# A change to a kernel

A Trainium2 kernel in raw Bass for eight cores. Each change is traced through the code before it is run; then its result is given, and at the end why.

## The reference

~~~python
import jax, jax.numpy as jnp
from jax import lax
import numpy as np
D_MODEL = 1024
BATCH = 8
SEQ = 8192
DEPTH = 1
DEC_BATCH = 32
DEC_SEQ = 2048
PAST_LEN = 128
MIX_WIDTH = D_MODEL
W_A = MIX_WIDTH // 2
W_B = MIX_WIDTH - W_A
HEAD_DIM = 64
N_HEADS_A = W_A // HEAD_DIM
N_HEADS_B = W_B // HEAD_DIM
CONV_A = 3
CONV_B = 31
RMS_EPS = 1e-6
LN_EPS = 1e-5
IN_COLS = 4 * W_A + 3 * W_B
SPLITS = (W_A, 2 * W_A, 3 * W_A, 4 * W_A, 4 * W_A + W_B, 4 * W_A + 2 * W_B)
kernel_name = "hybrid_gated_conv_conformer_encoder"
def rmsnorm(x, g):
    xf = x.astype(jnp.float32)
    y = xf * lax.rsqrt(jnp.mean(xf * xf, axis=-1, keepdims=True) + RMS_EPS)
    return (y * g.astype(jnp.float32)).astype(x.dtype)
def dwconv(x, w):
    k = w.shape[0]
    pad = k // 2
    return lax.conv_general_dilated(
        x, w[:, None, :].astype(x.dtype), window_strides=(1,), padding=[(pad, pad)],
        dimension_numbers=("NWC", "WIO", "NWC"), feature_group_count=x.shape[-1])
def head_layernorm(x, g, b):
    bsz, L, _ = x.shape
    xf = x.astype(jnp.float32).reshape(bsz, L, N_HEADS_B, HEAD_DIM)
    mu = jnp.mean(xf, axis=-1, keepdims=True)
    var = jnp.mean(jnp.square(xf - mu), axis=-1, keepdims=True)
    y = ((xf - mu) * lax.rsqrt(var + LN_EPS)).reshape(bsz, L, W_B)
    return (y * g.astype(jnp.float32) + b.astype(jnp.float32)).astype(x.dtype)
def mixer_layer(x, c, norm_g, w_ada, b_ada, w_in, conv_a_w, conv_b_w, conv_b_b, ln_g, ln_b, w_out):
    mod = jax.nn.silu(c) @ w_ada + b_ada
    shift, scale, gate = jnp.split(mod, 3, axis=-1)
    h = rmsnorm(x, norm_g) * (1.0 + scale[:, None, :]) + shift[:, None, :]
    p = h @ w_in
    a_in, a_b, a_c, a_z, b_v, b_g, b_z = jnp.split(p, SPLITS, axis=-1)
    y_a = a_b * dwconv(a_c * a_in, conv_a_w) * jax.nn.silu(a_z)
    u = b_v * jax.nn.sigmoid(b_g)
    u = dwconv(u, conv_b_w) + conv_b_b
    y_b = jax.nn.silu(head_layernorm(u, ln_g, ln_b)) * jax.nn.silu(b_z)
    y = jnp.concatenate([y_a, y_b], axis=-1) @ w_out
    return x + gate[:, None, :] * y
def run_trunk(x, c, norm_g, w_ada, b_ada, w_in, conv_a_w, conv_b_w, conv_b_b, ln_g, ln_b, w_out, final_g):
    for l in range(DEPTH):
        x = mixer_layer(x, c, norm_g[l], w_ada[l], b_ada[l], w_in[l], conv_a_w[l],
                        conv_b_w[l], conv_b_b[l], ln_g[l], ln_b[l], w_out[l])
    return rmsnorm(x, final_g)
def setup_inputs(seed: int = 0) -> dict:
    key = jax.random.key(seed)
    ks = jax.random.split(key, 16)
    f32 = jnp.float32
    D = D_MODEL
    x_prompt = jax.random.normal(ks[0], (BATCH, SEQ, D), f32)
    x_sample = jax.random.normal(ks[1], (DEC_BATCH, DEC_SEQ, D), f32)
    c_prompt = jax.random.normal(ks[2], (BATCH, D), f32)
    c_sample = jax.random.normal(ks[3], (DEC_BATCH, D), f32)
    norm_g = 1.0 + 0.02 * jax.random.normal(ks[4], (DEPTH, D), f32)
    w_ada = jax.random.normal(ks[5], (DEPTH, D, 3 * D), f32) * (D ** -0.5)
    b_ada = 0.02 * jax.random.normal(ks[6], (DEPTH, 3 * D), f32)
    w_in = jax.random.normal(ks[7], (DEPTH, D, IN_COLS), f32) * (D ** -0.5)
    conv_a_w = jax.random.normal(ks[8], (DEPTH, CONV_A, W_A), f32) * (CONV_A ** -0.5)
    conv_b_w = jax.random.normal(ks[9], (DEPTH, CONV_B, W_B), f32) * (CONV_B ** -0.5)
    conv_b_b = 0.02 * jax.random.normal(ks[10], (DEPTH, W_B), f32)
    ln_g = 1.0 + 0.02 * jax.random.normal(ks[11], (DEPTH, W_B), f32)
    ln_b = 0.02 * jax.random.normal(ks[12], (DEPTH, W_B), f32)
    w_out = jax.random.normal(ks[13], (DEPTH, MIX_WIDTH, D), f32) * (MIX_WIDTH ** -0.5)
    final_g = 1.0 + 0.02 * jax.random.normal(ks[14], (D,), f32)
    return {"x_prompt": x_prompt, "x_sample": x_sample, "c_prompt": c_prompt, "c_sample": c_sample,
            "norm_g": norm_g, "w_ada": w_ada, "b_ada": b_ada, "w_in": w_in,
            "conv_a_w": conv_a_w, "conv_b_w": conv_b_w, "conv_b_b": conv_b_b,
            "ln_g": ln_g, "ln_b": ln_b, "w_out": w_out, "final_g": final_g}
def reference(x_prompt, x_sample, c_prompt, c_sample, norm_g, w_ada, b_ada, w_in,
              conv_a_w, conv_b_w, conv_b_b, ln_g, ln_b, w_out, final_g):
    y_prompt = run_trunk(x_prompt, c_prompt, norm_g, w_ada, b_ada, w_in, conv_a_w,
                         conv_b_w, conv_b_b, ln_g, ln_b, w_out, final_g)
    y_sample = run_trunk(x_sample, c_sample, norm_g, w_ada, b_ada, w_in, conv_a_w,
                         conv_b_w, conv_b_b, ln_g, ln_b, w_out, final_g)
    return (y_prompt, y_sample)
~~~

## The kernel

This version passes the check below. Parts that the changes do not touch are left out, as marked.

~~~python
import contextlib
import numpy as np
import concourse.bass as bass
import concourse.mybir as mybir
from concourse.bass_utils import run_bass_kernel_spmd
F32 = mybir.dt.float32
BF16 = mybir.dt.bfloat16
AF = mybir.ActivationFunctionType
ALU = mybir.AluOpType
D = 1024
NT = 512
WA_ = 512
# ... lines 13 to 19 left out
PH = 8
MT = 1024
SH = 5
class Tracker:
# ... lines 24 to 39 left out
    def _sem(self, key):
        if key not in self.sems:
            self.nsem += 1
            self.sems[key] = self.stack.enter_context(self.nc.semaphore("sm%d" % self.nsem))
            self.count[key] = 0
        return self.sems[key]
    def _need(self, eng, evs):
# ... lines 47 to 53 left out
        for k, v in need.items():
            if self.waited[eng].get(k, 0) >= v:
                continue
            self.waited[eng][k] = v
            sem = self.sems[k]
            self.streams[eng].append(lambda e, sem=sem, v=v: e.wait_ge(sem, v))
    def _deps(self, eng, reads, writes):
# ... lines 61 to 73 left out
    def op(self, eng, fn, reads=(), writes=(), signal=True):
        self._touch(reads, writes)
        self._need(eng, self._deps(eng, reads, writes))
        self.pending[eng].append((tuple(reads), tuple(writes)))
        if signal:
            self.count[eng] += 1
            v = self.count[eng]
            sem = self.sems[eng]
            self.streams[eng].append(lambda e, fn=fn, sem=sem: fn(e).then_inc(sem, 1))
            ev = (eng, v)
            for rs, ws in self.pending[eng]:
# ... lines 85 to 89 left out
            self.pending[eng] = []
        else:
            self.streams[eng].append(lambda e, fn=fn: fn(e))
    def dma(self, eng, fn, reads=(), writes=(), semkey=None):
        self._touch(reads, writes)
        self._sem(semkey)
        self._need(eng, self._deps(eng, reads, writes))
# ... lines 97 to 99 left out
        self.streams[eng].append(lambda e, fn=fn, sem=sem: fn(e).then_inc(sem, 16))
# ... lines 101 to 117 left out
class Ring:
# ... lines 119 to 129 left out
    def unpin(self, key):
        self.pinned.discard(key[1])
def build_nc(seq_tiles=SEQ_TILES):
    nseq = len(seq_tiles)
    ntiles = sum(seq_tiles)
    nmac = ntiles // 2
    mac_seq, mac_first, mac_last, mac_halo = [], [], [], []
    nb = 0
    for s, n in enumerate(seq_tiles):
        for t in range(n // 2):
# ... lines 140 to 144 left out
            else:
                mac_halo.append(nb)
                nb += 1
    HC = 16 * nb
    nc = bass.Bass("TRN2", target_bir_lowering=False)
    x_d = nc.dram_tensor("x", [ntiles * NT, D], F32, kind="ExternalInput").ap()
    cT_d = nc.dram_tensor("cT", [D, nseq], F32, kind="ExternalInput").ap()
    ng_d = nc.dram_tensor("ngT", [128, 8], F32, kind="ExternalInput").ap()
    wada_d = nc.dram_tensor("w_ada", [D, 3 * D], F32, kind="ExternalInput").ap()
    badaT_d = nc.dram_tensor("b_adaT", [128, 24], F32, kind="ExternalInput").ap()
    bgate_d = nc.dram_tensor("b_gate", [nseq, D], F32, kind="ExternalInput").ap()
    win_d = nc.dram_tensor("w_in", [D, INC], F32, kind="ExternalInput").ap()
    ca_d = nc.dram_tensor("caT", [128, 4 * KA], F32, kind="ExternalInput").ap()
    wt_d = nc.dram_tensor("wtap", [128, 32 * SH * PH], F32, kind="ExternalInput").ap()
    cbb_d = nc.dram_tensor("cbb", [1, 512], F32, kind="ExternalInput").ap()
    lng_d = nc.dram_tensor("lngT", [128, 4], F32, kind="ExternalInput").ap()
    lnb_d = nc.dram_tensor("lnbT", [128, 4], F32, kind="ExternalInput").ap()
    wout_d = nc.dram_tensor("w_out", [D, D], F32, kind="ExternalInput").ap()
    fg_d = nc.dram_tensor("fg", [1, D], F32, kind="ExternalInput").ap()
    y_d = nc.dram_tensor("y", [ntiles * NT, D], F32, kind="ExternalOutput").ap()
    gate_d = nc.dram_tensor("gate_scratch", [nseq, D], F32).ap()
    u_d = nc.dram_tensor("u_scratch", [2, 512, PH, 128], BF16).ap()
    uh_d = nc.dram_tensor("uh_scratch", [512, PH, 2 * max(nb, 1)], BF16).ap()
# ... lines 168 to 171 left out
    with contextlib.ExitStack() as st:
# ... lines 173 to 181 left out
        VH = sb("VH", [128, 32, 2 * max(nb, 1)], BF16)
# ... lines 183 to 185 left out
        t1H = sb("t1H", [128, 4, max(nb, 1)], BF16)
# ... lines 187 to 189 left out
        BR = Ring("br", [sb("br%d" % i, [128, PH, 128], BF16) for i in range(2)], T)
# ... lines 191 to 251 left out
        def win_round(n, eng="gpsimd"):
            blk, kh = win_order[n]
            st_, keys = win_st[n % 3]
            T.op(eng, lambda e: e.tensor_copy(out=w_in_sb[:, 4 * kh:4 * kh + 4, blk * NT:(blk + 1) * NT], in_=st_.rearrange("p (k c) -> p k c", k=4)),
                 reads=keys, writes=[("w_in", blk, kh)])
        wo_st = {}
        def wo_load(n):
# ... lines 259 to 262 left out
        def wo_mul(n, eng="gpsimd"):
            kc, c = divmod(n, 4)
            w, wkey = wo_st.pop(n)
            T.op(eng, lambda e: e.tensor_tensor(out=w_out_sb[:, kc, c * 256:(c + 1) * 256], in0=w[:], in1=gate_bc[:, c * 256:(c + 1) * 256], op=ALU.mult),
                 reads=[wkey, "gate_bc"], writes=[("w_out", kc, c)])
            WS.unpin(wkey)
        wob = scT[:].rearrange("p k s -> p (k s)").bitcast(BF16)
        def wg_mul(n):
# ... lines 271 to 274 left out
            WS.unpin(wkey)
# ... lines 276 to 278 left out
        def wg_steps(s):
            steps = [lambda: load_gate(s)] + [lambda n=n: wo_load(n) for n in range(3)]
            for n in range(32):
                steps.append(lambda n=n: wg_mul(n))
                steps.append(lambda n=n: wg_store(s, n))
                steps.append(lambda n=n: wo_load(n + 3) if n + 3 < 32 else None)
# ... lines 285 to 291 left out
        def a_load(i, subs=range(4), after=()):
            m, q = divmod(i, 2)
            for sub in subs:
                xbuf, xkey = XB.next(pin=True)
                T.dma("sync", lambda e, xbuf=xbuf, r=4 * q + sub: e.dma_start(out=xbuf[:, 0:D], in_=x_v[m, r]),
                      reads=list(after), writes=[xkey], semkey=("xl", xkey[1]))
                a_bufs[sub] = (xbuf, xkey)
# ... lines 299 to 306 left out
        def a_scale(xbuf, xkey, dst, dkey, c, np_=128, eng="scalar"):
            if eng == "scalar":
# ... lines 309 to 314 left out
            XB.unpin(xkey)
# ... lines 316 to 318 left out
        def xbar(i, sub):
            hT = hTb[i % 2]
            T.dma("sync", lambda e: e.dma_start_transpose(out=hT[:, :, sub * 128:(sub + 1) * 128], in_=xs[:, sub, 0:D]),
                  reads=[("xs", sub)], writes=[("hTs", i % 2, sub)], semkey=("xt", i % 2, sub))
        def h_mod(i, kc, eng="scalar"):
            hT, s = hTb[i % 2], mac_seq[i // 2]
            r, w = [("hTs", i % 2, sub) for sub in range(4)] + ["gsT", "shT"], [("hT", i % 2, kc)]
            if eng == "scalar":
# ... lines 327 to 331 left out
        def turn_tile(i):
            hT, s = hTb[i % 2], mac_seq[i // 2]
            for kc in range(8):
                pb, pkey = PB.next()
                pt = pb[:].bitcast(BF16)
                for sub in range(4):
                    pe_transpose(xs[:, sub, kc * 128:(kc + 1) * 128], ("xs", sub), 128, pt, pkey, sub * 128, sub == 3)
# ... lines 339 to 346 left out
        a_load(0)
        for sub in range(4):
            xbuf, xkey = a_bufs[sub]
            c = a_square(xbuf, [xkey], xs[:, sub, 0:D + 1], ("xs", sub))
            a_scale(xbuf, xkey, xs[:, sub, 0:D], ("xs", sub), c, eng="gpsimd")
        mbank, mbkey = PB.next(pin=True)
        for kc in range(8):
# ... lines 354 to 367 left out
            if kc >= 4:
                for k2 in (2 * kc - 8, 2 * kc - 7):
                    pb, pkey = PB.next()
                    pt = pb[:].bitcast(BF16)
                    for sub in range(4):
                        pe_transpose(xs[:, sub, k2 * 128:(k2 + 1) * 128], ("xs", sub), 128, pt, pkey, sub * 128, sub == 3)
# ... lines 374 to 379 left out
        PB.unpin(mbkey)
# ... lines 381 to 393 left out
        TP.unpin(mkey)
        TP.unpin(ifkey)
# ... lines 396 to 404 left out
        a_load(1)
# ... lines 406 to 410 left out
        def halo_load():
            for c0 in range(0, nb, 8):
                xbuf, xkey = XB.next(pin=True)
                nrow = 16 * min(8, nb - c0)
                xn, xnkey = XN.next(pin=True)
                bs = [(m, b) for m, b in enumerate(mac_halo) if b is not None and c0 <= b < c0 + 8]
# ... lines 417 to 426 left out
        def halo_turn():
            for k2 in range(8):
                pb, pkey = PB.next()
                pt = pb[:].bitcast(BF16)
                for n, (c0, nrow, xbuf, xkey, xnf, xnkey, keys) in enumerate(hal):
# ... lines 432 to 434 left out
            for c0, nrow, xbuf, xkey, xnf, xnkey, keys in hal:
                XN.unpin(xnkey)
            segs = {}
            for m, b in enumerate(mac_halo):
# ... lines 439 to 449 left out
        wc_stage = [(w[:], [("wc", n)]) for n, w in enumerate(WC.bufs)]
# ... lines 451 to 461 left out
        def wc_build(h, eng):
            w, keys = wc_stage[h] if h < 5 else wc_stage[h - 5]
            T.op(eng, lambda e: e.tensor_tensor(
                out=w.rearrange("p (a c) -> p a c", c=16), in0=taps(h).unsqueeze(2).to_broadcast([128, 160, 16]),
                in1=mask[:].unsqueeze(1).to_broadcast([128, 160, 16]), op=ALU.mult), reads=(gbkeys if h < 5 else [wt2[1]]) + ["mask"], writes=keys)
            wc_slot[h] = (w, keys, None)
# ... lines 468 to 475 left out
        def gate_load(kc, after=()):
            gate_st[kc] = mod_load(kc, 2, pin=True, after=after)
        def gate_piece(kc):
            if kc == 0:
                gate_st["bank"] = PB.next(pin=True)
                gate_st["bias"] = TP.next(pin=True)
                bb, bk = gate_st["bias"]
                for q in range(4):
                    T.dma("sync", lambda e, q=q: e.dma_start(out=bb[32 * q:32 * q + nseq, 0:256], in_=bgate_d[:, q * 256:(q + 1) * 256]),
                          writes=[(bk, q)] + ([bk] if q == 0 else []), semkey=("gb", q))
            bank, bkey = gate_st["bank"]
            xbuf, xkey = gate_st[kc]
            for q in range(4):
                T.op("tensor", lambda e, q=q: e.matmul(
                    bank[32 * q:32 * q + 32, 0:256], lhsT=scT[:, kc, :], rhs=xbuf[:, q * 256:(q + 1) * 256],
                    start=(kc == 0), stop=(kc == 7), tile_position=(0, 32 * q)),
                    reads=["scT", xkey], writes=[bkey], signal=(q == 3))
            XB.unpin(xkey)
            if kc == 7:
                bb, bk = gate_st["bias"]
                for q in range(4):
                    T.op("vector", lambda e, q=q: e.tensor_tensor(out=bb[32 * q:32 * q + nseq, 0:256], in0=bank[32 * q:32 * q + nseq, 0:256],
                                                                  in1=bb[32 * q:32 * q + nseq, 0:256], op=ALU.add),
                         reads=[bkey, bk, (bk, q)], writes=[(bk, q)])
                    T.dma("sync", lambda e, q=q: e.dma_start(out=gate_d[:, q * 256:(q + 1) * 256], in_=bb[32 * q:32 * q + nseq, 0:256]),
                          reads=[bk, (bk, q)], writes=[("gate_d", q)], semkey=("st_gate", q))
                TP.unpin(bk)
                PB.unpin(bkey)
        def load_gate(s):
            T.dma("sync", lambda e: e.dma_start(out=gate_bc[:], in_=gate_d[s:s + 1, :].partition_broadcast(128)),
                  reads=[("gate_d", q) for q in range(4)], writes=["gate_bc"], semkey="ld_gate")
        def mm1(i, col0, n=NT):
# ... lines 508 to 516 left out
            for kc in range(8):
                T.op("tensor", lambda e, bank=bank, kc=kc: e.matmul(bank[:, 0:n], lhsT=w_in_sb[:, kc, col0:col0 + 128], rhs=hT[:, kc, 0:n],
                                                                    start=(kc == 0), stop=(kc == 7)),
                     reads=[("w_in", blk, kc // 4), ("hT", i % 2, kc)] + ([("hTs", i % 2, sub) for sub in range(4)] if kc == 7 else []),
# ... lines 521 to 541 left out
        KIND = {"glu": (5, 4, AF.Tanh, 0.5), "a1": (0, 2, AF.Copy, 1.0), "a2": (3, 1, AF.Silu, 1.0)}
        def second(kind, i, j, t, tkey, bank, bkey):
            if kind == "glu":
                u_mul(j, t, tkey, bank, bkey)
            elif kind == "a1":
# ... lines 547 to 550 left out
        def pair_half(kind, i, j, h):
            ba, bb_, func, scale = KIND[kind]
            bank, bkey = mm1(i, (bb_ if h else ba) * NT + j * 128)
            if h == 0:
                t, tkey = half[kind] = TP.next(pin=True)
                act_to(t, tkey, bank, bkey, func, scale)
            else:
                t, tkey = half.pop(kind)
                second(kind, i, j, t, tkey, bank, bkey)
                TP.unpin(tkey)
        def pair(kind, i, j):
            pair_half(kind, i, j, 0)
            pair_half(kind, i, j, 1)
        def pair_all(kind, i, mid=None):
            ba, bb_, func, scale = KIND[kind]
# ... lines 566 to 573 left out
            for j in range(4):
                bank, bkey = mm1(i, bb_ * NT + j * 128)
                t, tkey = held[j]
                second(kind, i, j, t, tkey, bank, bkey)
                TP.unpin(tkey)
        def halo_pair(kind, j):
            ba, bb_, func, scale = KIND[kind]
            if True:
                bank, bkey = mm1(None, ba * NT + j * 128, HC)
                t, tkey = TP.next()
                act_to(t, tkey, bank, bkey, func, scale, HC)
                bank2, bkey2 = mm1(None, bb_ * NT + j * 128, HC)
                if kind == "glu":
                    uh, uhkey = halo_u
                    T.op("vector", lambda e, j=j, t=t, bank2=bank2: e.scalar_tensor_tensor(
                        out=uh[:, j * HC:(j + 1) * HC].rearrange("p (s n) -> p n s", s=PH), in0=t[:, 0:HC].rearrange("p (n s) -> p n s", s=PH),
                        scalar=1.0, in1=bank2[:, 0:HC].rearrange("p (n s) -> p n s", s=PH), op0=ALU.add, op1=ALU.mult),
                        reads=[tkey, bkey2], writes=[(uhkey, j)] + ([uhkey] if j == 0 else []))
                    T.dma("sync", lambda e, j=j: e.dma_start(out=uh_d[j * 128:(j + 1) * 128],
                                                             in_=uh[:, j * HC:(j + 1) * HC].rearrange("p (s n) -> p s n", s=PH)),
                          reads=[uhkey, (uhkey, j)], writes=[("uhd", j)], semkey=("uh", j))
                else:
                    T.op("vector", lambda e, j=j, t=t, bank2=bank2: e.tensor_tensor(
                        out=t1H[:, j, :], in0=bank2[:, 0:HC].rearrange("p (b t) -> p b t", t=16)[:, :, 0],
                        in1=t[:, 0:HC].rearrange("p (b t) -> p b t", t=16)[:, :, 0], op=ALU.mult),
                        reads=[tkey, bkey2], writes=["t1H"])
        def halo_back():
            for j in range(4):
                T.dma("sync", lambda e, j=j: e.dma_start(out=VH[:, 8 * j:8 * j + 8, :],
                                                         in_=uh_d[j * 128:(j + 1) * 128].rearrange("(g c) s n -> (c s) g n", c=16)),
                      reads=[("uhd", j)], writes=[("VH", j)], semkey=("vh", j))
# ... lines 605 to 609 left out
        def v_left(m):
            if mac_first[m]:
                T.op("gpsimd", lambda e: e.memset(V[:, :, 0:2], 0.0), writes=["Vl"])
            else:
                T.op("gpsimd", lambda e: e.tensor_copy(out=V[:, :, 0:2], in_=V[:, :, 128:130]), reads=[("V", j) for j in range(4)], writes=["Vl"])
        def v_right(m):
            b = mac_halo[m]
            if b is None:
                T.op("gpsimd", lambda e: e.memset(V[:, :, 130:132], 0.0), writes=["Vr"])
            else:
                T.op("gpsimd", lambda e: e.tensor_copy(out=V[:, :, 130:132], in_=VH[:, :, 2 * b:2 * b + 2]), reads=[("VH", j) for j in range(4)], writes=["Vr"])
# ... lines 621 to 635 left out
        def conv(m, h):
# ... lines 637 to 645 left out
            if wkey is not None:
                WC.unpin(wkey)
# ... lines 648 to 658 left out
            def evac():
# ... lines 660 to 665 left out
                PB.unpin(bkey)
# ... lines 667 to 674 left out
            def var():
                T.op("vector", lambda e: e.reduce_sum(out=ls[:, 2, :], in_=sqb[0][:].rearrange("p (r c) -> p r c", r=PH), axis=mybir.AxisListType.X),
                     reads=[sqb[1], lskey], writes=[lskey])
                SQ.unpin(sqb[1])
            def scale():
# ... lines 680 to 690 left out
                TP.unpin(ob[1])
                LS.unpin(lskey)
            steps = [evac, lambda: (mean(), centre()) and None, square, var, scale]
            if h % 2 == 1:
                got = []
                def turn():
                    if len(BR.pinned) == len(BR.bufs):
                        return False
                    got.extend(BR.next(pin=True))
# ... lines 700 to 703 left out
                    XN.unpin(xnkey)
                    return None
                tts = {}
                def swish(q):
                    def f():
# ... lines 709 to 716 left out
                        if q == 1:
                            BR.unpin(brkey)
                        return None
                    return f
                def gated(q):
                    def f():
# ... lines 723 to 727 left out
                        TP.unpin(ttkey)
# ... lines 729 to 758 left out
        def conv_a(m, q, j, eng="vector"):
            box = []
            tr = [("t1", j, q), "t1h0" if q == 0 else "t1h1", "caT"]
            tv = t1[:, j, q].rearrange("p r n -> p (r n)")
            def tap0():
                if spare(TP) < 2:
                    return False
                box.extend(TP.next(pin=True))
                acc, akey = box
                T.op(eng, lambda e: e.tensor_scalar(out=acc, in0=tv[:, 0:NT], scalar1=caT[:, j * KA:j * KA + 1], scalar2=None, op0=ALU.mult),
                     reads=tr, writes=[akey])
            def tap(k):
                acc, akey = box
                T.op(eng, lambda e, k=k: e.scalar_tensor_tensor(out=acc, in0=tv[:, k * 128:k * 128 + NT],
                                                                     scalar=caT[:, j * KA + k:j * KA + k + 1],
                                                                     in1=acc, op0=ALU.mult, op1=ALU.add),
                     reads=tr + [akey], writes=[akey])
            def gate():
                acc, akey = box
                gv, gkey = gated_rows(0, m, q, j)
                T.op(eng, lambda e: e.tensor_tensor(out=gv, in0=acc, in1=gv, op=ALU.mult),
                     reads=[akey, gkey], writes=[gkey])
                ready.add((0, m, q, j))
                TP.unpin(akey)
            lnq.append([tap0, lambda: tap(1), lambda: tap(2), gate])
        d_bufs = {}
        def d_load(m, q, sub):
            xbuf, xkey = XB.next(pin=True)
            T.dma("sync", lambda e: e.dma_start(out=xbuf[:, 0:D], in_=x_v[m, 4 * q + sub]), writes=[xkey], semkey=("xl", xkey[1]))
            d_bufs[(m, q, sub)] = (xbuf, xkey)
        fin = []
        def d_group(m, q, n):
            sub, h = divmod(n, 2)
            r = 4 * q + sub
            bank, bkey = PB.next()
            for kc in range(8):
                assert (kc // 4, m, q, kc % 4) in ready
                gv, gkey = gated_rows(kc // 4, m, q, kc % 4)
                T.op("tensor", lambda e, kc=kc, gv=gv: e.matmul(
                    bank[:], lhsT=gv[:, sub * 128:(sub + 1) * 128], rhs=w_out_sb[:, kc, h * NT:(h + 1) * NT],
                    start=(kc == 0), stop=(kc == 7)),
                    reads=[gkey, ("w_out", kc, 2 * h), ("w_out", kc, 2 * h + 1)], writes=[bkey], signal=(kc == 7))
            tick()
            xbuf, xkey = d_bufs[(m, q, sub)]
            T.op("vector", lambda e: e.tensor_tensor(out=xbuf[:, h * NT:(h + 1) * NT], in0=bank[:], in1=xbuf[:, h * NT:(h + 1) * NT], op=ALU.add),
                 reads=[bkey, xkey], writes=[xkey])
            if h == 1:
                c = cur["e"] % 8
                cur["e"] += 1
                jb, jkey = TP.next()
                T.op("scalar", lambda e: e.activation(out=TPT[jkey[1]][:].bitcast(BF16)[:, 0:D + 1], in_=xbuf[:], func=AF.Square, scale=1.0 / 32, accum_out=ssE[:, c:c + 1]),
                     reads=[xkey, "xeps"], writes=[jkey, ("ssE", c)])
                fin.append((xbuf, xkey, m, r, c))
        fin2 = []
        def d_pow():
            xbuf, xkey, m, r, c = fin.pop(0)
            T.op("gpsimd", lambda e: e.tensor_tensor(out=rsE[:, c:c + 1], in0=ssE[:, c:c + 1], in1=mhalf[:, 0:1], op=ALU.pow),
                 reads=[("ssE", c), "mhalf"], writes=[("rsE", c)])
            fin2.append((xbuf, xkey, m, r, c))
        def d_finish():
            xbuf, xkey, m, r, c = fin2.pop(0)
            T.op("vector", lambda e: e.scalar_tensor_tensor(out=xbuf[:, 0:D], in0=xbuf[:, 0:D], scalar=rsE[:, c:c + 1], in1=fg_bc[:],
                                                            op0=ALU.mult, op1=ALU.mult),
                 reads=[xkey, ("rsE", c), "fg_bc"], writes=[xkey])
            stq.append((xbuf, xkey, m, r))
        stq = []
        def y_store():
            xbuf, xkey, m, r = stq.pop(0)
            T.dma("sync", lambda e: e.dma_start(out=y_v[m, r], in_=xbuf[:, 0:D]),
                  reads=[xkey], writes=[("ydram", xkey[1])], semkey=("xst", xkey[1]))
            XB.unpin(xkey)
        def last_of_seq(m):
            return mac_last[m] and m + 1 < nmac
        def a_next(i, n):
            if n < 4:
                xbuf, xkey = a_bufs[n]
                a_bufs[n] = (xbuf, xkey, a_square(xbuf, [xkey], xs[:, n, 0:D + 1], ("xs", n)))
            if 1 <= n < 5:
                xbuf, xkey, c = a_bufs[n - 1]
                a_scale(xbuf, xkey, xs[:, n - 1, 0:D], ("xs", n - 1), c)
            if 2 <= n < 6 and i > 2:
# ... lines 840 to 846 stand in the diff
            pm = m - 1
            for f in ev.get(lo - 1, ()):
                f()
            order = list(range(lo, 36))
            if i == 1:
                order = PERIOD_1
            if i == ntiles - 1:
                order = list(range(16)) + list(range(32, 36)) + list(range(24, 32))
            for g in order:
                if g < 8:
                    j, h = divmod(g, 2)
                    pair_half("glu", i, j, h)
                elif g < 16:
                    j, h = divmod(g - 8, 2)
                    pair_half("a1", i, j, h)
                elif g < 24:
                    if pm >= 0:
                        d_group(pm, q, g - 16)
                elif g < 32:
                    j, h = divmod(g - 24, 2)
                    pair_half("a2", i, j, h)
                elif g < 36:
                    zb(i, g - 32)
                else:
                    zb(i - 1, g - 40)
                for f in ev.get(g, ()):
                    f()
        def events(i):
            m, q = divmod(i, 2)
            pm = m - 1
            nxt = i + 1 if i + 1 < ntiles else None
            last = i == ntiles - 1
            ev = {}
            def at(g, f, *a):
                ev.setdefault(g, []).append(lambda: f(*a))
            if q == 1 and i > 1:
                at(-1, v_left, m)
                at(-1, v_right, m)
                at(-1, t1_rows1, m)
            for j in range(4):
                if i > 1:
                    at(2 * j + 1, u_store, i, j)
                    if q == 1:
                        at(2 * j + 5, v_load, m, j)
            if q == 1 and i > 1:
                at(15, t1_rows0, m)
            if q == 1:
                cg = LAST if last else CONV if i > 1 else CONV_0
                if i > 1:
# ... lines 896 to 902 stand in the diff
                for n in range(6):
                    at(1 + 2 * n, a_next, nxt, n)
                for n in range(8):
                    at(24 + n, h_mod, nxt, n)
            if pm >= 0:
                for sub in range(4):
                    if last:
                        continue
                    at((-1, -1, 9, 11)[sub], d_load, pm, q, sub)
                    at(18 + 2 * sub, d_pow)
                    at(20 + 2 * sub, d_finish)
                    at(22 + 2 * sub, y_store)
                if q == 1 and last_of_seq(pm) and not last:
                    for k in range(4):
                        at(25 + 2 * k, wg_load, mac_seq[m], k)
                if q == 0:
                    for j in range(4):
                        at(2 * j, conv_a, pm, 0, j)
                        at(25 + 2 * j, conv_a, pm, 1, j)
            if last:
                for j in range(4):
                    at(32 + j, conv_a, m, 0, j)
                    at(25 + 2 * j, conv_a, m, 1, j)
            if i + 2 < ntiles and i > 0:
                for sub in range(4):
                    at((27, 29, 31, 33)[sub] if pm >= 0 else 32 + sub, a_load, i + 2, (sub,))
            return ev
        halo_u = BR.next(pin=True)
        halo_u = (halo_u[0][:].rearrange("p r c -> p (r c)"), halo_u[1])
        halo_load()
        for n in range(5, 8):
            win_round(n)
            win_load(n + 3)
        pair_all("glu", 0)
        for j in range(4):
            u_store(0, j)
        pair_all("a1", 0)
        for n in range(5):
            a_next(1, n)
        halo_scale()
        for n in range(8, 14):
            win_round(n)
            if n + 3 < 14:
                win_load(n + 3)
        turn_tile(1)
        for j in range(4):
            pair("glu", 1, j)
            u_store(1, j)
            if j < 3:
                wc_build(j, "vector")
        if nb:
            halo_turn()
# ... lines 955 to 1013 stand in the diff
        for p, f, *a in wo_ev:
            if p < 24:
                ev.setdefault(P[p], []).append(lambda f=f, a=a: f(*a))
        period(1, ev, 8)
        bg = [f for s in range(1, nseq) for f in wg_steps(s)]
        bg_slots = 36 * (seq_tiles[0] - 2)
        bg_at = [3 * 36 + n * bg_slots // max(len(bg), bg_slots) for n in range(len(bg))]
        for i in range(2, ntiles):
            ev = events(i)
            for f, t in zip(bg, bg_at):
                if t // 36 == i:
                    ev.setdefault(t % 36, []).append(f)
            if i == 2:
                for p, f, *a in wo_ev:
                    if p >= 24:
                        ev.setdefault(p - 24, []).append(lambda f=f, a=a: f(*a))
            period(i, ev)
        m = nmac - 1
        rows = [(m - 1, 1)] * (m > 0) + [(m, 0), (m, 1)]
        loads = [(a, b, sub) for a, b in rows for sub in range(4)]
        while stq:
            y_store()
        for _ in range(6):
            d_load(*loads.pop(0))
        k = 0
        for a, b in rows:
            if a == m and b == 0:
                while lnq:
                    tick()
            for n in range(8):
                d_group(a, b, n)
                if k >= 2 and k % 2 == 0:
                    d_pow()
                if k >= 4 and k % 2 == 0:
                    d_finish()
                if k >= 5 and k % 2 == 1:
                    y_store()
                    if loads:
                        d_load(*loads.pop(0))
                k += 1
            if a == m - 1 and last_of_seq(a):
                for n in range(4):
                    wg_load(mac_seq[m], n)
        d_pow()
        while fin2:
            d_finish()
            y_store()
        while stq:
            y_store()
        T._need("sync", [(k, v) for k, v in T.count.items() if isinstance(k, tuple) and k[0] == "xst"])
        T.emit()
    return nc
def _core_inputs(k, x_prompt, x_sample, c_prompt, c_sample, shared):
    xs4 = x_sample[4 * k:4 * k + 4].reshape(-1, D)
    x = np.concatenate([x_prompt[k], xs4], axis=0)
    cT = np.ascontiguousarray(np.concatenate([c_prompt[k][None], c_sample[4 * k:4 * k + 4]], axis=0).T)
    m = {"x": np.ascontiguousarray(x, dtype=np.float32), "cT": cT.astype(np.float32)}
    m.update(shared)
    return m
def _wtap(w):
    out = np.zeros((16, PH, 32, SH, PH), np.float32)
    wg = w.reshape(KB, 32, 16)
    for s in range(PH):
        for m in range(SH):
            for r in range(PH):
                tap = PH * (m - 2) + s - r + 15
                if 0 <= tap < KB:
                    out[:, s, :, m, r] = wg[tap].T
    return np.ascontiguousarray(out.reshape(128, 32 * SH * PH))
def _shared(norm_g, w_ada, b_ada, w_in, conv_a_w, conv_b_w, conv_b_b, ln_g, ln_b, w_out, final_g):
    f = lambda a: np.ascontiguousarray(np.asarray(a, dtype=np.float32))
    return {
        "ngT": f(np.asarray(norm_g)[0].reshape(8, 128).T),
        "w_ada": f(np.asarray(w_ada)[0]),
        "b_adaT": f(np.asarray(b_ada)[0].reshape(24, 128).T),
        "b_gate": f(np.asarray(b_ada)[0][2 * D:].reshape(1, D).repeat(5, axis=0)),
        "w_in": f(np.asarray(w_in)[0]),
        "caT": f(np.asarray(conv_a_w)[0].reshape(KA, 4, 128).transpose(2, 1, 0).reshape(128, 4 * KA)),
        "wtap": _wtap(np.asarray(conv_b_w, dtype=np.float32)[0]),
        "cbb": f(np.asarray(conv_b_b)[0].reshape(1, 512)),
# ... lines 1094 to 1115 left out
~~~

## The check

Each version is built for the chip and then run in the instruction-level simulator with its race detector on. The run must end, and the outputs must be finite and agree with the reference within bounds. A version can fail by a data race, a semaphore race, a deadlock, NaN or inf, wrong values, a read of memory that it has not written, or a refusal by the build. The simulator fills memory that was never written with NaN and refuses most reads of bytes that still belong to an earlier tile. The race detector takes semaphore waits and drains, with what follows from them, as order. Queue order serves between TensorE's matmuls and transposes, except in the row-tile case below; on another engine it does not order a compute instruction's write after an earlier compute instruction's read, whatever the distance. It also counts as data races, when nothing orders them, two engines on one PSUM bank and 32-partition quadrant, reads included; two matmuls from different row tiles of one tiling mode into one bank and quadrant; and two Pool instructions in which different Q7 cores both read or both write the same 16 partitions, the cores being counted from each operand's start partition. A wait on an engine's compute instruction covers its earlier compute instructions. Most reads of SBUF or PSUM bytes last written under another tensor's name are refused, padding included.

## Change 1, to the kernel above

~~~diff
--- before.py
+++ after.py
@@ -840,7 +840,7 @@
                 xbar(i, n - 2)
         CONV = (14, 17, 20, 23, 25, 27, 29, 31)
         PERIOD_1 = list(range(40, 44)) + list(range(8, 16)) + list(range(24, 36))
-        CONV_0 = tuple(PERIOD_1[p] for p in (2, 4, 6, 8, 10, 13, 16, 19))
+        CONV_0 = tuple(PERIOD_1[p] for p in (0, 0, 2, 4, 6, 8, 11, 14))
         LAST = (9, 11, 13, 15, 33, 35, 25, 26)
         def period(i, ev, lo=0):
             m, q = divmod(i, 2)
@@ -896,7 +896,8 @@
                     at(5, wc_load, 0)
                     at(5, wc_load, 1)
                 for n, g in enumerate(cg):
-                    at(g, conv, m, n)
+                    if i > 1 or n > 0:
+                        at(g, conv, m, n)
                     if n + 2 < 8 and i > 1:
                         at(g, wc_load, n + 2)
             if nxt is not None and i > 1:
@@ -955,59 +956,60 @@
         for j in range(4):
             v_load(0, j)
         taps_keep()
-        wc_build(3, "gpsimd")
-        wc_build(4, "gpsimd")
+        wc_build(3, "vector")
+        wc_build(4, "vector")
         for n in range(6):
             gate_load(n)
-        for j in range(4):
-            pair("a2", 0, j)
-        gate_piece(0)
-        gate_load(6)
-        for kind in ("glu", "a1"):
-            for j in range(4):
-                if nb:
-                    halo_pair(kind, j)
-                if j % 2 == 1:
-                    n = (1 if kind == "glu" else 3) + j // 2
-                    gate_piece(n)
-                    if n == 1:
-                        gate_load(7)
-                    elif ntiles > 2:
-                        a_load(2, (n - 2,))
-            if kind == "glu" and nb:
-                halo_back()
         T.dma("sync", lambda e: e.dma_start(out=cbb_bc[:], in_=cbb_d.partition_broadcast(128)), writes=["cbb"], semkey="ld_cbb")
         T.dma("sync", lambda e: e.dma_start(out=fg_bc[:], in_=fg_d.partition_broadcast(128)), writes=["fg_bc"], semkey="ld_fg")
+        for j in range(3):
+            pair("a2", 0, j)
+        if nb:
+            for j in range(4):
+                halo_pair("glu", j)
+            halo_back()
+        for j in range(4):
+            if nb:
+                halo_pair("a1", j)
+            if j % 2 == 1:
+                gate_piece(j // 2)
+                gate_load(6 + j // 2)
+        BR.unpin(halo_u[1])
+        v_left(0)
+        v_right(0)
+        pair("a2", 0, 3)
+        gate_piece(2)
+        if ntiles > 2:
+            a_load(2, (0,))
+        conv(0, 0)
         ev = events(1)
         def at(g, f, *a):
             ev.setdefault(g, []).insert(0, lambda: f(*a))
         P = PERIOD_1
-        for h, p, eng in ((5, 3, "vector"), (6, 5, "vector"), (7, 7, "vector")):
+        for h, p, eng in ((5, 2, "vector"), (6, 4, "vector"), (7, 6, "vector")):
             at(P[p], wc_build, h, eng)
         at(P[8], lambda: TP.unpin(wt2[1]))
-        for h, p in enumerate((0, 1, 3, 8, 9, 16, 18, 20)):
+        for h, p in enumerate((0, 1, 2, 6, 7, 14, 16, 18)):
             at(P[p], wc_store, h)
         if ntiles > 2:
-            at(P[0], a_load, 2, (3,))
+            for sub in range(1, 4):
+                at(P[sub - 1], a_load, 2, (sub,))
             for n in range(5):
                 at(P[(1, 2, 3, 4, 6)[n]], a_next, 2, n)
             for sub in range(4):
                 at(P[7], xbar, 2, 3 - sub)
             for n in range(8):
                 at(P[11 + n], h_mod, 2, n)
-        for n in range(5, 8):
-            at(P[n - 5], gate_piece, n)
-        at(P[0], BR.unpin, halo_u[1])
-        at(P[0], v_right, 0)
-        at(P[0], v_left, 0)
+        for n in range(3, 8):
+            at(P[n - 3], gate_piece, n)
         at(P[11], t1_rows1, 0)
         at(P[11], t1_rows0, 0)
-        at(P[3], load_gate, 0)
+        at(P[5], load_gate, 0)
         for n in range(3):
-            at(P[8], wo_load, n)
+            at(P[6], wo_load, n)
         wo_ev = []
         for n in range(32):
-            p = 11 + n * 27 // 32
+            p = 8 + n * 30 // 32
             wo_ev.append((p, wo_mul, n, "vector" if n % 2 else "gpsimd"))
             if n + 3 < 32:
                 wo_ev.append((p + 1, wo_load, n + 3))
~~~

### Trace

1. The hunks, in order.
   - `CONV_0` moves from PERIOD_1 positions (2,4,6,8,10,13,16,19) to (0,0,2,4,6,8,11,14). This touches conv banks, V and the weight stages.
   - `events`: `conv(m, 0)` is skipped when i = 1.
   - Prologue: `wc_build(3/4)` goes from gpsimd to vector. The cbb and fg DMAs, a2 pairs, halo pairs and gate pieces are reordered (XB, TP, PB, BR). `v_left(0)`, `v_right(0)` and `conv(0, 0)` move ahead of period 1.
   - Period 1: builds move to P2/P4/P6 and stores to P0,1,2,6,7,14,16,18. Three `a_load(2)` calls go to P0..P2, gate pieces 3..7 to P0..P4, `load_gate` to P5 and `wo_load` to P6. `wo_mul` starts at 8 with a slope of 30/32.

2. Position table: P[0..3] = 40..43, P[4..11] = 8..15, P[12..23] = 24..35. In the new version conv(0,0) is in the prologue. conv 1 is at P0, 2 at P2, 3 at P4, 4 at P6, 5 at P8, 6 at P11 and 7 at P14. The pair (0, 0) in the tuple has its first entry suppressed by `if i > 1 or n > 0`, so conv 0 runs once. For i > 1 the condition is true and nothing changes.

3. Does conv(0,0) see its input? The order is `v_load(0, j)` for four j, then halo_pair("glu") writing `uh_d`, then `halo_back` writing ("VH", j), then `v_left(0)` and `v_right(0)`. `v_right` reads `("VH", j)` and writes "Vr"; `v_left` memsets columns 0:2 because mac 0 is first. All of that is recorded before `conv(0, 0)`. The read list of conv is left out, but it already had to name these keys in the old order. Stage 0 was filled by `wc_build(0, "vector")`. The cbb DMA is now issued earlier still, so the bias is recorded before the conv's evac. Closed.

4. Weight stages. `wc_build(h)` for h = 5,6,7 overwrites stages 0,1,2.
   - Build 5 at P2: conv 0 is in the prologue and store 0 at P0.
   - Build 6 at P4: conv 1 at P0 and store 1 at P1.
   - Build 7 at P6: conv 2 at P2 and store 2 at P2.
   - Consumers: conv 5 at P8, 6 at P11 and 7 at P14, all after their builds; stores 5..7 at P14, 16 and 18 also come after.

   In P2, `insert(0, ...)` makes store 2 and build 5 run ahead of the appended conv 2, and they touch stages 2 and 0 separately. Could a store after its conv find the slot gone? Stores 5, 6 and 7 already came after their convs in the old order (P16 after P13, P18 after P16, P20 after P19), so a store can follow its conv. The new stores 0..4 come after or beside their convs in the same way. Closed.

5. Stages 3 and 4 are defined in omitted lines. Could they share bytes with w_out_sb or the WS buffers? Old: conv 4 at P10, store 4 at P9, first wo_mul at 11. New: conv 4 at P6, store 4 at P7, first wo_mul at 8. Stage 3: conv at P4, store at P6. The first mul still follows every reader. `wo_load` ran in the old P8 ahead of store 3, conv 3 and conv 4; in the new P6 it runs ahead of store 3 and conv 4, so no new inversion is formed.

6. Taps. `wc_build(3)` and `(4)` read `gbkeys`, builds 5..7 read `wt2`. `load_gate` at P5 writes gate_bc later than before. Vector is legal for this tensor_tensor, as builds 0..2 show with the same operands: output w, taps and mask. `TP.unpin(wt2[1])` at P8 follows build 7 at P6.

7. XB slots. Six gate loads are pinned. Piece 0 frees one and load 6 takes it: 6. Piece 1, load 7: 6. Piece 2, then `a_load(2,(0,))`: 5 gate + 1 = 6. In P0 the later-inserted `gate_piece(3)` runs first, then a_load sub 1: 4 + 2 = 6. P1: piece 4, a_next(2,0), a_load sub 2: 3 + 3. P2: piece 5, a_next(2,1), a_load sub 3: 2 + 4 = 6. The peak equals the old peak of 6.
   a_next needs: n=0 at P1 (loaded in prologue), n=1 at P2 (loaded P0), n=2 at P3 (loaded P1), n=3 at P4 (loaded P2), n=4 at P6. All are present, and the xbars at P7 follow.

8. Gate chain. Pieces 0,1,2 are in the prologue and 3..7 at P0..P4, so each kc runs once, in order, with `start=(kc == 0)`. The four matmuls write four separate quadrants of one pinned bank. By the Trainium skill's PSUM page, `first_mm` clears only the bank × quadrants written, so the four starts do not clear each other. Conv and pair matmuls between pieces take other banks because the gate bank is pinned. Piece 7 at P4 stores gate_d, and `load_gate` at P5 reads the `("gate_d", q)` keys. Closed.

9. Ring pressure is the side effect. The gate bank and bias TP now stay pinned through P4, while convs 0..3 are open; before, conv 0 started at P2 just after piece 7. Even if no evac ran until then, four conv banks and the gate bank make five of eight, leaving three. TP additionally holds wt2 until P8. Printed steps such as `spare(TP) < 2 ... return False` and the BR test in `turn` defer rather than fail, but the TP size and the evac guard are left out. A small residue remains for an exhausted ring at build.
   The halo pairs use unpinned `TP.next()`, yet no conv is queued until they have all run, so no tick can take their tile between act_to and the multiply.

10. BR. `BR.unpin(halo_u[1])` now follows all halo pairs. The uh DMA reads `[uhkey, (uhkey, j)]`, so a later BR writer on that key waits for it. The first `turn` belongs to conv 1, after P0.

11. z operands. zb(0,0) runs at g=40, ahead of the P0 events that hold conv 1. zb(0,1) is at P1 ahead of conv 3 at P4, zb(0,2) at P2 ahead of conv 5, and zb(0,3) at P3 ahead of conv 7. For tile 1, zb(1, j) stays at P20..P23, after the convs as before, so the omitted `swish` code had to cope with that order already. It now waits longer, which adds to step 9's pressure but not to a data fault.

12. w_out. wo_mul n=31 falls at 8 + 930//32 = 37, which is g=13 of tile 2, before d_group at g=16. First trips: mul 0 and 1 at 8, loads 3 and 4 at 9, mul 2 at 9, load 5 and mul 3 at 10. For every n, mul n+3 is at least 2 positions after mul n, and load n+3 is exactly 1 after, so each load precedes its mul. At most three WS tiles are pinned. The first three loads at P6 precede mul 0 at P8, and gate_bc is recorded at P5.

13. Deadlock across queues: each wait emitted by `_need` names events of ops recorded earlier, and the gate group signals at q == 3. Moving blocks in the recording order keeps the waits pointing backward. The removed prologue blocks take their waits with them, and every moved op re-derives its own waits from its keys.

14. Weighing. No printed line gives a race, stale read or missing producer. The riskiest new access is `conv(0, 0)` ahead of period 1, closed by `v_left(0)`, `v_right(0)` and `halo_back()` being recorded ahead of it. Next comes build 5 over stage 0, closed by conv 0 in the prologue and store 0 at P0. The remaining doubt is ring exhaustion in omitted lines, which would show as a build refusal. The forecast is a pass.

Verdict before the run: it passes the check (chance of passing: 85 in 100).

### Result

The version passed the check.

## Why change 1 passed

A near version produced NaN or inf:

~~~text
NonfiniteError: gate_scratch has 131072 nan elements, 100%
~~~

From that version to this one:

~~~diff
--- before.py
+++ after.py
@@ -841,5 +841,5 @@
         CONV = (14, 17, 20, 23, 25, 27, 29, 31)
         PERIOD_1 = list(range(40, 44)) + list(range(8, 16)) + list(range(24, 36))
-        CONV_0 = tuple(PERIOD_1[p] for p in (0, 0, 1, 3, 5, 8, 11, 14))
+        CONV_0 = tuple(PERIOD_1[p] for p in (0, 0, 2, 4, 6, 8, 11, 14))
         LAST = (9, 11, 13, 15, 33, 35, 25, 26)
         def period(i, ev, lo=0):
@@ -897,5 +897,5 @@
                     at(5, wc_load, 1)
                 for n, g in enumerate(cg):
-                    if i > 1 or n > 1:
+                    if i > 1 or n > 0:
                         at(g, conv, m, n)
                     if n + 2 < 8 and i > 1:
@@ -957,12 +957,12 @@
             v_load(0, j)
         taps_keep()
-        wc_build(3, "gpsimd")
-        wc_build(4, "gpsimd")
+        wc_build(3, "vector")
+        wc_build(4, "vector")
         for n in range(6):
             gate_load(n)
         T.dma("sync", lambda e: e.dma_start(out=cbb_bc[:], in_=cbb_d.partition_broadcast(128)), writes=["cbb"], semkey="ld_cbb")
         T.dma("sync", lambda e: e.dma_start(out=fg_bc[:], in_=fg_d.partition_broadcast(128)), writes=["fg_bc"], semkey="ld_fg")
-        pair("a2", 0, 0)
-        pair("a2", 0, 1)
+        for j in range(3):
+            pair("a2", 0, j)
         if nb:
             for j in range(4):
@@ -978,10 +978,9 @@
         v_left(0)
         v_right(0)
-        for j in range(2):
-            pair("a2", 0, 2 + j)
-            gate_piece(2 + j)
-            if ntiles > 2:
-                a_load(2, (j,))
-            conv(0, j)
+        pair("a2", 0, 3)
+        gate_piece(2)
+        if ntiles > 2:
+            a_load(2, (0,))
+        conv(0, 0)
         ev = events(1)
         def at(g, f, *a):
@@ -994,6 +993,6 @@
             at(P[p], wc_store, h)
         if ntiles > 2:
-            at(P[0], a_load, 2, (2,))
-            at(P[1], a_load, 2, (3,))
+            for sub in range(1, 4):
+                at(P[sub - 1], a_load, 2, (sub,))
             for n in range(5):
                 at(P[(1, 2, 3, 4, 6)[n]], a_next, 2, n)
@@ -1002,9 +1001,9 @@
             for n in range(8):
                 at(P[11 + n], h_mod, 2, n)
-        for n in range(4, 8):
-            at(P[n - 4], gate_piece, n)
+        for n in range(3, 8):
+            at(P[n - 3], gate_piece, n)
         at(P[11], t1_rows1, 0)
         at(P[11], t1_rows0, 0)
-        at(P[3], load_gate, 0)
+        at(P[5], load_gate, 0)
         for n in range(3):
             at(P[6], wo_load, n)
~~~

The weakest place is the `gate_scratch` round trip: `gate_piece(7)` stores the last sums into `gate_d`, and `load_gate(0)` broadcasts row 0 to 128 partitions.

The local `at` uses `insert(0, ...)`, so among calls given the same slot the later-registered runs first. `_deps` can only find writers already recorded. This rule comes from the code.

In the near version, `at(P[n - 4], gate_piece, n)` puts piece 7 at `P[3]`, and the later `at(P[3], load_gate, 0)` lands in front of it. The load is recorded before the four stores. Its `("gate_d", q)` reads therefore find no writer, and it fetches unwritten DRAM. The message fits: 128 × 1024 = 131072 elements, 100% NaN, is the broadcast read's size; the tensor itself, with nseq = 5, has 5120. It names the tensor but not the pair, yet the order is fixed by the code.

Here pieces 3 to 7 run at `P[0]` to `P[4]`, and `at(P[5], load_gate, 0)` follows one slot later. Before the change, piece 7 was at `P[2]` and the load at `P[3]`. On a chip the near order would load whatever the scratch held; not run.

The trace in hindsight. The forecast was right. Step 8 decided it: piece 7 at P4, `load_gate` at P5, though it never tested a shared slot.

Step 7 is false: "P2: piece 5, a_next(2,1), a_load sub 3: 2 + 4 = 6". `a_next(2, 1)` scales sub 0 and unpins its buffer, so the count is 2 + 3 = 5; the peak of 6 stands.

Step 9 is false: "while convs 0..3 are open" and "five of eight". Piece 7 is inserted ahead of conv 3 at P4, so only convs 0, 1 and 2 precede the unpin, at most four banks.

Steps 3, 5, 9 and 11 leaned on left-out lines (conv reads, stages 3 and 4, ring sizes, `swish`). The pass settles the ring-exhaustion doubt for this build.

To carry over. When a change moves a DRAM scratch store and its reload among event slots filled with `insert(0, ...)`, expand each shared slot in its real run order, because a reload recorded before its store gets no wait on it.
